# A change to a kernel

A Trainium2 kernel in Tile for eight cores. Each change is traced through the code before it is run; then its result is given, and at the end why.

## The inputs

From the reference program:

~~~python
D_MODEL = 2048
BATCH = 1
SEQ = 256
DEPTH = 1
HEAD_DIM = 128
N_ATT_HEADS = 8
N_KV_GROUPS = 2
HEADS_PER_GROUP = N_ATT_HEADS // N_KV_GROUPS
ATT_WIDTH = N_ATT_HEADS * HEAD_DIM
KV_WIDTH = N_KV_GROUPS * HEAD_DIM
N_CONV_GROUPS = 8
CONV_WIDTH = N_CONV_GROUPS * HEAD_DIM
MIX_WIDTH = ATT_WIDTH + CONV_WIDTH
N_MIX_GROUPS = N_ATT_HEADS + N_CONV_GROUPS
N_BRANCH = 3
CMP_BLOCK = 32
CMP_STRIDE = 16
CMP_HIDDEN = 512
SLC_BLOCK = 64
N_SELECT = 16
WINDOW = 512
Q_BLOCK = 128
CONV_K = 3
PEER_HEADS = 8
N_KEYS = 128
N_EXPERTS = N_KEYS * N_KEYS
PEER_QDIM = 256
PEER_HALF = PEER_QDIM // 2
PEER_TOPK = 16
TOKEN_CHUNK = 128
ALPHA = (2.0 * DEPTH) ** 0.25
BETA = (8.0 * DEPTH) ** -0.25
LN_EPS = 1e-5
RMS_EPS = 1e-6
NEG_INF = -1e30
FORCE_BONUS = 1e4
SPLIT_SIZES = (ATT_WIDTH, KV_WIDTH, KV_WIDTH, KV_WIDTH, KV_WIDTH, KV_WIDTH, KV_WIDTH,
               N_ATT_HEADS * N_BRANCH, CONV_WIDTH, CONV_WIDTH, CONV_WIDTH)
IN_WIDTH = sum(SPLIT_SIZES)
~~~

The reference program's inputs, by name, type and shape, before any split over the cores:

~~~text
x: bfloat16 [1, 256, 2048]
w_in: bfloat16 [1, 2048, 5656]
cmp_k_pos: bfloat16 [1, 32, 128]
cmp_k_w1: bfloat16 [1, 4096, 512]
cmp_k_b1: bfloat16 [1, 512]
cmp_k_w2: bfloat16 [1, 512, 128]
cmp_v_pos: bfloat16 [1, 32, 128]
cmp_v_w1: bfloat16 [1, 4096, 512]
cmp_v_b1: bfloat16 [1, 512]
cmp_v_w2: bfloat16 [1, 512, 128]
conv_w: bfloat16 [1, 3, 1024]
head_norm_g: bfloat16 [1, 2048]
w_out: bfloat16 [1, 2048, 2048]
ln1_g: bfloat16 [1, 2048]
ln1_b: bfloat16 [1, 2048]
w_query: bfloat16 [1, 2048, 2048]
sub_keys: bfloat16 [1, 8, 2, 128, 128]
expert_u: bfloat16 [1, 16384, 2048]
expert_v: bfloat16 [1, 16384, 2048]
ln2_g: bfloat16 [1, 2048]
ln2_b: bfloat16 [1, 2048]
~~~

## The kernel

This version passes the check below. Parts that the changes do not touch are left out, as marked.

~~~python
import contextlib
import concourse.bass as bass
from concourse import mybir
from concourse.masks import make_identity
BF = mybir.dt.bfloat16
FH = mybir.dt.float16
F32 = mybir.dt.float32
I32 = mybir.dt.int32
U32 = mybir.dt.uint32
A = mybir.AluOpType
AF = mybir.ActivationFunctionType
AX = mybir.AxisListType
GRP = [list(range(8))]
ALL = ("core_a", "core_b", "hbm")
ALPHA = 2.0 ** 0.25
NEG = -1e30
def input_shard_spec():
    return {
        "cmp_k_w1": (None, ALL, None),
        "cmp_v_w1": (None, ALL, None),
        "conv_w": (None, None, ALL),
        "w_out": (None, None, ALL),
        "ln1_g": (None, ALL),
        "ln1_b": (None, ALL),
        "w_query": (None, None, ALL),
        "sub_keys": (None, ALL, None, None, None),
        "expert_u": (None, ALL, None),
        "expert_v": (None, ALL, None),
    }
def kernel(tc, ins, outs):
    nc = tc.nc
    V, S, P, T, Y = nc.vector, nc.scalar, nc.gpsimd, nc.tensor, nc.sync
    out = outs[0]
    ds = bass.ds
    with contextlib.ExitStack() as es:
        C = es.enter_context(tc.sbuf_pool(name="const", bufs=1))
        M = es.enter_context(tc.sbuf_pool(name="main", bufs=1))
        ET = mybir.EngineType
        es.enter_context(tc.manual_schedule(engines={ET.SP, ET.PE, ET.DVE, ET.Activation}))
        PA = es.enter_context(tc.psum_pool(name="pa", bufs=4))
        PT = es.enter_context(tc.psum_pool(name="pt", bufs=2))
        PY = es.enter_context(tc.psum_pool(name="py", bufs=1))
        def pa(shape=(128, 512), dt=F32):
            return PA.tile(list(shape), dt, tag="a", name="pa")
        def pt(shape, dt):
            return PT.tile(list(shape), dt, tag="t", name="pt")
        def after(late, early):
            tc.add_manual_dep(late.ins, early.ins.name, mybir.DependencyInfo(mybir.DependencyClass.Sync, mybir.DependencyReason.DATA), reason="load pacing")
        def allgather(dst, src, pat):
            with tc.collective(replica_groups=GRP, shared_outs=[dst], sems=1) as cc:
                n = cc.remote_dma_broadcast_einops(dst, src, remote_sem=cc.sems[0], repeat=pat)
                cc.wait_inc(cc.sems[0], n, acquire=[dst])
        def gather(k, dst, src, pat):
            n = cc.remote_dma_broadcast_einops(dst, src, remote_sem=cc.sems[k], repeat=pat)
            cc.wait_inc(cc.sems[k], n, acquire=[dst])
        pY = Y.partition_id()
        pV = V.partition_id()
        pS = S.partition_id()
        S.preload_act_table_set("natural_log_exp_and_others")
        UTp = es.enter_context(tc.sbuf_pool(name="utp", bufs=1))
        UST = es.enter_context(tc.sbuf_pool(name="ust", bufs=6))
        E = tc.sbuf_pool(name="early", bufs=1)
        E2 = E.__enter__()
        eoff = [0]
        def etile(shape, name, dt=BF):
            t = UTp.tile(shape, dt, name=name, offset=eoff[0])
            n = 2
            for d in shape[1:]:
                n *= d
            eoff[0] += n
            return t
        x = etile([128, 2, 2048], "x")
        for i in range(2):
            Y.dma_start(out=x[:, i, :], in_=ins["x"][0, i * 128:(i + 1) * 128, :])
        w_in = ins["w_in"][0].rearrange("(k p) c -> p k c", p=128)
        loads = {}
        def wload(off, n, name):
            t = etile([128, 16, n], name)
            loads[name] = Y.dma_start(out=t[:], in_=w_in[:, :, ds(off, n)])
            return t
        wkv = wload(pY * 256 + 1024, 256, "wkv")
        wq_ = wload(pY * 128, 128, "wq_")
        w1 = []
        for nm in ("cmp_k_w1", "cmp_v_w1"):
            t = etile([128, 4, 512], "t_" + nm)
            Y.dma_start(out=t[:], in_=ins[nm][0].rearrange("(q d) c -> d q c", d=128))
            w1.append(t)
        wu = wload(pY * 128 + 2584, 128, "wu")
        w2 = []
        for nm in ("cmp_k_w2", "cmp_v_w2"):
            t = E2.tile([128, 4, 128], BF, name="t_" + nm)
            Y.dma_start(out=t[:], in_=ins[nm][0].rearrange("(q d) c -> d q c", d=128))
            w2.append(t)
        wgc = wload(pY * 128 + 4632, 128, "wgc")
        wgb = wload(pY * 128 + 3608, 128, "wgb")
        wo = M.tile([128, 16, 256], BF, name="wo", tag="S2")
        Y.dma_start(out=wo[:], in_=ins["w_out"][0].rearrange("(k p) c -> p k c", p=128))
        skr = E2.tile([128, 2, 128], BF, name="skr")
        Y.dma_start(out=skr[:], in_=ins["sub_keys"][0, 0].rearrange("h k c -> k h c"))
        wqr = M.tile([128, 16, 256], BF, name="wqr", tag="S3")
        Y.dma_start(out=wqr[:], in_=ins["w_query"][0].rearrange("(k p) c -> p k c", p=128))
        KV = etile([128, 8, 2, 256], "KV", FH)
        PHA = etile([62, 8, 512], "PHA", FH)
        GA = E2.tile([24, 8, 256], FH, name="GA")
        MX = M.tile([128, 16, 256], FH, name="MX", tag="S4")
        SA = E2.tile([8, 512], FH, name="SA")
        HT = M.tile([128, 16, 256], FH, name="HT", tag="S5")
        RA = C.tile([128, 6, 8, 16], FH, name="RA")
        cst = contextlib.ExitStack()
        cc = cst.enter_context(tc.collective(replica_groups=GRP, shared_outs=[KV[:], PHA[:], GA[:], MX[:], SA[:], HT[:], RA[:]], sems=8))
        U = ins["expert_u"][0]
        UB, ULD, UT = {}, {}, []
        gate_of = {}
        def u_load(n):
            if n >= 32:
                return
            e, h = n // 2, n % 2
            UB[n] = UST.tile([128, 1024], BF, name="ut")
            ULD[n] = Y.dma_start(out=UB[n][:], in_=U[e * 128:(e + 1) * 128, h * 1024:(h + 1) * 1024])
            if n in gate_of:
                after(ULD[n], gate_of[n])
            elif n >= 4:
                after(ULD[n], ULD[n - 4])
        udone = [0]
        def uh(cnt, engs="VS"):
            for c in range(cnt):
                n = udone[0]
                if n >= 32:
                    return
                udone[0] += 1
                e, h = n // 2, n % 2
                if n not in UB:
                    u_load(n)
                if h == 0:
                    UT.append(UTp.tile([128, 16, 128], BF, name=f"UT{e}", offset=e * 4096))
                psx = pt([128, 8, 128], BF)
                for k in range(8):
                    T.transpose(psx[:, k, :], UB[n][:, k * 128:(k + 1) * 128], idb[:])
                (V.tensor_copy if engs[c % len(engs)] == "V" else S.copy)(UT[e][:, h * 8:(h + 1) * 8, :], psx[:])
        idb = C.tile([128, 128], BF, name="idb")
        make_identity(nc, idb[:])
        bias = E2.tile([128, 2, 256], F32, name="bias")
        P.iota(bias[:], pattern=[[-128, 2], [1, 256]], base=0, channel_multiplier=-1, allow_small_or_imprecise_dtypes=True)
        biasc = E2.tile([128, 2, 16], F32, name="biasc")
        P.iota(biasc[:], pattern=[[-256, 2], [32, 16]], base=31, channel_multiplier=-2, allow_small_or_imprecise_dtypes=True)
        rowv = E2.tile([128, 1], F32, name="rowv")
        P.memset(rowv[:], 1.0)
        P.affine_select(out=rowv[:], in_=rowv[:], pattern=[[0, 1]], compare_op=A.is_ge, fill=0.0, base=-31, channel_multiplier=1)
        iot = C.tile([128, 80], F32, name="iot")
        P.iota(iot[:], pattern=[[1, 80]], base=0, channel_multiplier=0, allow_small_or_imprecise_dtypes=True)
        ioc = M.tile([128, 128], FH, name="ioc")
        P.iota(ioc[:], pattern=[[1, 128]], base=0, channel_multiplier=0, allow_small_or_imprecise_dtypes=True)
        bi = E2.tile([128, 128], I32, name="bi")
        P.iota(bi[:], pattern=[[1, 128]], base=128, channel_multiplier=-1)
        bi2 = E2.tile([128, 16], I32, name="bi2")
        P.iota(bi2[:], pattern=[[1, 16]], base=128, channel_multiplier=-1)
        hO = M.tile([128, 2, 4, 4, 32], FH, name="hO")
        P.memset(hO[:], 0.0)
        idh = C.tile([128, 128], FH, name="idh")
        V.tensor_copy(idh[:], idb[:])
        ones_b = C.tile([128, 128], BF, name="ones_b")
        V.memset(ones_b[:], 1.0)
        ones_h = E2.tile([128, 1], FH, name="ones_h")
        V.memset(ones_h[:], 1.0)
        c256 = E2.tile([128, 1], FH, name="c256")
        V.memset(c256[:], 1.0 / 256)
        c8 = E2.tile([8, 128], FH, name="c8")
        V.memset(c8[:], 1.0 / 8)
        e5 = C.tile([128, 1], F32, name="e5")
        V.memset(e5[:], 1e-5)
        e6 = C.tile([128, 1], F32, name="e6")
        V.memset(e6[:], 1e-6)
        one = C.tile([128, 1], F32, name="one")
        V.memset(one[:], 1.0)
        slt = E2.tile([128, 8], F32, name="slt")
        r16 = E2.tile([128, 8], F32, name="r16")
# ... lines 177 to 179 left out
        slope = E2.tile([128, 1], F32, name="slope")
        V.tensor_copy(slope[:], slt[:, ds(pV, 1)])
        p16 = C.tile([128, 1], F32, name="p16")
        V.tensor_copy(p16[:], r16[:, ds(pV, 1)])
        V.tensor_scalar(bias[:], bias[:], slope[:], None, A.mult)
        P.affine_select(out=bias[:], in_=bias[:], pattern=[[128, 2], [-1, 256]], compare_op=A.is_ge, fill=NEG, base=0, channel_multiplier=1)
        V.tensor_scalar(biasc[:], biasc[:], slope[:], 0.5, A.mult, A.mult)
        P.affine_select(out=biasc[:], in_=biasc[:], pattern=[[128, 2], [-16, 16]], compare_op=A.is_ge, fill=NEG, base=-31, channel_multiplier=1)
        blk = C.tile([128, 128], F32, name="blk")
        bif = E2.tile([128, 128], F32, name="bif")
        V.tensor_scalar(bi[:], bi[:], 31, None, A.bitwise_and)
        V.tensor_copy(bif[:], bi[:])
        V.tensor_scalar(blk[:], bif[:], 0.0, 1.0 / 2048, A.is_equal, A.mult)
        bif16 = E2.tile([128, 16], F32, name="bif16")
        V.tensor_scalar(bi2[:], bi2[:], 15, None, A.bitwise_and)
        V.tensor_copy(bif16[:], bi2[:])
        fold = C.tile([128, 32], FH, name="fold")
        V.memset(fold[:], 0.0)
        V.tensor_scalar(fold[:, 0:16], bif16[:], 0.0, None, A.is_equal)
        sel = E2.tile([62, 2, 15], FH, name="sel")
        for j in range(2):
            V.tensor_copy(sel[:, j, :], idh[0:62, ds(pV // 4 * 15 + 32 * j, 15)])
        gs = E2.tile([24, 3], FH, name="gs")
        V.tensor_copy(gs[:], idh[0:24, ds(pV * 3, 3)])
        PH = E2.tile([62, 512], FH, name="PH")
        V.memset(PH[:], 0.0)
        z = E2.tile([128, 258], F32, name="z")
        V.memset(z[:, 0:2], 0.0)
        xT = M.tile([128, 16, 256], BF, name="xT", tag="S1")
        for i in range(2):
            for h in range(2):
                ps = pt([128, 8, 128], BF)
                for k in range(8):
                    T.transpose(ps[:, k, :], x[:, i, (h * 8 + k) * 128:(h * 8 + k + 1) * 128], idb[:])
                eng = S.copy if h == 0 else V.tensor_copy
                eng(xT[:, h * 8:(h + 1) * 8, i * 128:(i + 1) * 128], ps[:])
        rows = E2.tile([24, 128], BF, name="rows")
        posr = E2.tile([64, 128], BF, name="posr")
        wg = E2.tile([128, 2, 24], BF, name="wg")
        S.dma_start(out=wg[:], in_=ins["w_in"][0, ds(pS * 256, 256), 2560:2584].rearrange("(k p) c -> p k c", p=128))
        S.dma_start(out=posr[0:32, :], in_=ins["cmp_k_pos"][0])
        S.dma_start(out=posr[32:64, :], in_=ins["cmp_v_pos"][0])
        S.dma_start(out=rows[0:3, :], in_=ins["conv_w"][0])
        S.dma_start(out=rows[3:4, :], in_=ins["head_norm_g"][0:1, ds(pS * 128, 128)])
        S.dma_start(out=rows[4:5, :], in_=ins["head_norm_g"][0:1, ds(pS * 128 + 1024, 128)])
        S.dma_start(out=rows[5:9, :], in_=ins["cmp_k_b1"][0].rearrange("(b p) -> b p", p=128))
        S.dma_start(out=rows[9:13, :], in_=ins["cmp_v_b1"][0].rearrange("(b p) -> b p", p=128))
        S.dma_start(out=rows[13:15, :], in_=ins["ln1_g"][0].rearrange("(b p) -> b p", p=128))
        S.dma_start(out=rows[15:17, :], in_=ins["ln1_b"][0].rearrange("(b p) -> b p", p=128))
        def warm(n):
            ps = pa()
            for _ in range(n):
                T.matmul(ps[:], lhsT=ones_b[:], rhs=xT[:, 0:2, :].rearrange("p a t -> p (a t)"), start=True, stop=True)
        warm(8)
        def projT(w):
            ps = pa()
            for k in range(16):
                T.matmul(ps[:, 0:256], lhsT=w[:, k, :], rhs=xT[:, k, :], start=k == 0, stop=k == 15)
            return ps
        kvo = E2.tile([128, 2, 256], FH, name="kvo")
# ... lines 240 to 243 left out
        xo = E2.tile([128, 2, 256], BF, name="xo")
# ... lines 245 to 248 left out
        go = E2.tile([24, 256], FH, name="go")
# ... lines 250 to 254 left out
        vec = C.tile([128, 17], F32, name="vec")
        V.tensor_copy(vec[:], prow[:, 0:17])
        posT = E2.tile([128, 64], F32, name="posT")
        V.tensor_copy(posT[:], prow[:, 32:96])
        pos4 = E2.tile([128, 2, 4], F32, name="pos4")
        V.tensor_copy(pos4[:], posT[:].rearrange("p (j s) -> p j s", j=2)[:, :, ds(pV * 4, 4)])
        qT = E2.tile([128, 256], FH, name="qT")
# ... lines 262 to 264 left out
        blk4 = E2.tile([128, 2, 4, 2, 15], FH, name="blk4")
# ... lines 266 to 270 left out
        vT = E2.tile([128, 2, 256], FH, name="vT")
# ... lines 272 to 274 left out
        for b in range(2):
            t = E2.tile([128, 256], FH, name=f"kT{b}")
# ... lines 277 to 285 left out
        vN = E2.tile([128, 2, 256], FH, name="vN")
# ... lines 287 to 298 left out
        gate = E2.tile([128, 2, 3], F32, name="gate")
# ... lines 300 to 304 left out
        W_ = []
        nm = E2.tile([128, 2, 3], F32, name="nm")
        sm = E2.tile([128, 2, 3], F32, name="smm")
        for i in range(2):
            n = 128 * (i + 1)
            sc = E2.tile([128, 2, n], F32, name=f"sc{i}")
            V.tensor_tensor(sc[:], scp[i][:, 0:2 * n].rearrange("p (b n) -> p b n", b=2), bias[:, i:i + 1, 0:n].to_broadcast([128, 2, n]), A.add)
            V.tensor_reduce(nm[:, i, 0:2], sc[:], AX.X, A.max, negate=True)
            Pm = E2.tile([128, 2 * n], FH, name=f"Pm{i}")
# ... lines 314 to 319 left out
        co = E2.tile([128, 2, 3], F32, name="co")
# ... lines 321 to 323 left out
        for i in range(2):
# ... lines 325 to 332 left out
            pT = E2.tile([128, 4, 128], FH, name=f"pT{i}")
# ... lines 334 to 336 left out
        us = E2.tile([128, 256], F32, name="us")
# ... lines 338 to 342 left out
        xh = E2.tile([128, 4, 2, 15], F32, name="xh")
        V.tensor_tensor(xh[:], px[:, 0:120].rearrange("p (c j n) -> p c j n", c=4, j=2),
                        vec[:, 5:13].rearrange("p (j c) -> p c j", j=2).unsqueeze(3).to_broadcast([128, 4, 2, 15]), A.add)
        gu = E2.tile([128, 4, 2, 15], F32, name="gu")
# ... lines 347 to 349 left out
        ge = E2.tile([128, 4, 2, 15], F32, name="ge")
# ... lines 351 to 353 left out
        HS = E2.tile([128, 4, 2, 15], FH, name="HS")
        V.tensor_tensor(HS[:], xh[:], ge[:], A.mult)
        for i in range(2):
            nb = i + 1
            o = PY.tile([128, 512], F32, name=f"yp{i}")
# ... lines 359 to 363 left out
        kcT = E2.tile([128, 16], FH, name="kcT")
        vcN = E2.tile([16, 128], FH, name="vcN")
# ... lines 366 to 375 left out
        scc = E2.tile([128, 2, 16], F32, name="scc")
        V.tensor_tensor(scc[:, :, 0:15], pc[:, 0:32].rearrange("p (i n) -> p i n", i=2)[:, :, 0:15], biasc[:, :, 0:15], A.add)
        V.tensor_reduce(nm[:, :, 2:3].rearrange("p i o -> p (i o)"), scc[:, :, 0:15], AX.X, A.max, negate=True)
        Pc = E2.tile([128, 2, 16], FH, name="Pc")
# ... lines 380 to 388 left out
        pTc = E2.tile([16, 2, 128], FH, name="pTc")
# ... lines 390 to 392 left out
        sq = E2.tile([128, 256], BF, name="sq")
# ... lines 394 to 398 left out
        rsA = E2.tile([128, 256], F32, name="rsA")
        S.activation(rsA[:], ssA[:, 0:256], AF.Ln, scale=1.0 / 128, bias=e6[:])
        S.activation(rsA[:], rsA[:], AF.Exp, scale=-0.5)
        cy = E2.tile([128, 256], F32, name="cy")
        V.tensor_scalar(cy[:], z[:, 0:256], vec[:, 0:1], None, A.mult)
        V.scalar_tensor_tensor(out=cy[:], in0=z[:, 1:257], scalar=vec[:, 1:2], in1=cy[:], op0=A.mult, op1=A.add)
        V.scalar_tensor_tensor(out=cy[:], in0=z[:, 2:258], scalar=vec[:, 2:3], in1=cy[:], op0=A.mult, op1=A.add)
        mixA = E2.tile([128, 256], FH, name="mixA")
        for i in range(2):
            V.scalar_tensor_tensor(out=mixA[:, i * 128:(i + 1) * 128], in0=oT[i][:, 0:128], scalar=vec[:, 3:4], in1=rsA[:, i * 128:(i + 1) * 128], op0=A.mult, op1=A.mult)
        V.tensor_tensor(cy[:], psb[:, 0:256], cy[:], A.mult)
        sqC = E2.tile([128, 256], BF, name="sqC")
        S.activation(sqC[:], cy[:], AF.Square)
        ssC = pa()
        T.matmul(ssC[:, 0:256], lhsT=ones_b[:], rhs=sqC[:], start=True, stop=True)
        rsC = E2.tile([128, 256], F32, name="rsC")
        S.activation(rsC[:], ssC[:, 0:256], AF.Ln, scale=1.0 / 128, bias=e6[:])
        S.activation(rsC[:], rsC[:], AF.Exp, scale=-0.5)
        mixC = E2.tile([128, 256], FH, name="mixC")
        V.scalar_tensor_tensor(out=mixC[:], in0=cy[:], scalar=vec[:, 4:5], in1=rsC[:], op0=A.mult, op1=A.mult)
        gather(3, MX[:, 0:8, :], mixA[:], "R p t -> S p R t")
        gather(7, MX[:, 8:16, :], mixC[:], "R p t -> S p R t")
        uh(4, "VS")
        yh = E2.tile([128, 2, 256], FH, name="yh")
        ysq = E2.tile([128, 2, 256], FH, name="ysq")
        yp = [PY.tile([128, 512], F32, name=f"yp{b}") for b in range(2)]
# ... lines 425 to 431 left out
        for b in range(2):
            V.scalar_tensor_tensor(out=yh[:, b, :], in0=xo[:, b, :], scalar=ALPHA, in1=yp[b][:, 0:256], op0=A.mult, op1=A.add)
            S.activation(ysq[:, b, :], yh[:, b, :], AF.Square, scale=0.0625)
        for n in range(4, 8):
# ... lines 436 to 442 left out
        st = E2.tile([1, 512], FH, name="st")
        V.tensor_copy(st[:, 0:256], pst[0:1, 0:256])
        S.copy(st[:, 256:512], pst2[0:1, 0:256])
        gather(4, SA[:], st[:], "R o f -> S (R o) f")
        uh(1, "V")
        pss = pa()
        gate_of[8] = T.matmul(pss[:], lhsT=c8[:], rhs=SA[:], start=True, stop=True)
        m2 = E2.tile([128, 256], F32, name="m2")
        S.activation(m2[:], pss[:, 0:256], AF.Square)
        y = E2.tile([128, 2, 256], F32, name="y")
        V.tensor_tensor(y[:, 0, :], yh[:, 0, :], pss[:, 0:256], A.subtract)
        var = E2.tile([128, 256], F32, name="var")
        V.tensor_tensor(var[:], pss[:, 256:512], m2[:], A.subtract)
        S.activation(var[:], var[:], AF.Ln, bias=e5[:])
        S.activation(var[:], var[:], AF.Exp, scale=-0.5)
        V.tensor_tensor(y[:, 1, :], yh[:, 1, :], pss[:, 0:256], A.subtract)
        for n in range(8, 12):
            u_load(n)
        hT = E2.tile([128, 2, 256], FH, name="hT")
        for b in range(2):
            V.scalar_tensor_tensor(out=y[:, b, :], in0=y[:, b, :], scalar=vec[:, 13 + b:14 + b], in1=var[:], op0=A.mult, op1=A.mult)
            if b == 0:
                S.activation(hT[:, b, :], y[:, b, :], AF.Identity, bias=vec[:, 15 + b:16 + b])
            else:
                V.tensor_scalar(hT[:, b, :], y[:, b, :], vec[:, 15 + b:16 + b], None, A.add)
        gather(5, HT[:].rearrange("p (r b) t -> p r b t", b=2), hT[:], "R p b t -> S p R b t")
        skT = C.tile([128, 2, 128], BF, name="skT")
        psk = pt([128, 2, 128], BF)
        for hf in range(2):
            T.transpose(psk[:, hf, :], skr[:, hf, :], idb[:])
        V.tensor_copy(skT[:], psk[:])
        uh(6, "VS")
        pqT = E2.tile([128, 2, 256], FH, name="pqT")
        for hf in range(2):
            ps = pa()
            for k in range(16):
                ev = T.matmul(ps[:, 0:256], lhsT=wqr[:, k, hf * 128:(hf + 1) * 128], rhs=HT[:, k, :], start=k == 0, stop=k == 15)
                gate_of[12] = gate_of.get(12, ev)
            (V.tensor_copy if hf == 0 else S.copy)(pqT[:, hf, :], ps[:, 0:256])
            if hf == 0:
                for n in range(12, 16):
                    u_load(n)
        psq = PY.tile([128, 2, 2, 128], F32, name="yp0")
        gA = M.tile([128, 16, 256], FH, name="gA", tag="S1")
        def a_blk(e):
            ps = pa()
            for k in range(16):
                T.matmul(ps[:, 0:256], lhsT=UT[e][:, k, :], rhs=HT[:, k, :], start=k == 0, stop=k == 15)
            S.activation(gA[:, e, :], ps[:, 0:256], AF.Gelu_apprx_tanh)
        for i in range(2):
            for hf in range(2):
                T.matmul(psq[:, i, hf, :], lhsT=pqT[:, hf, i * 128:(i + 1) * 128], rhs=skT[:, hf, :], start=True, stop=True)
        scs = M.tile([128, 2, 2, 128], F32, name="scs", tag="S3")
        for i in range(2):
            (V.tensor_copy if i == 0 else S.copy)(scs[:, i], psq[:, i])
        E.__exit__(None, None, None)
        VP = es.enter_context(tc.sbuf_pool(name="vp", bufs=1, reuse_waits="tile"))
        Vq = [VP.tile([128, 16, 512], BF, name=f"Vq{q}") for q in range(4)]
        vl = []
        def v_load(cnt):
            for _ in range(cnt):
                n = len(vl)
                if n >= 16:
                    return
                q, g = n // 4, n % 4
                d = Y.dma_start(out=Vq[q][:, g * 4:(g + 1) * 4, :], in_=ins["expert_v"][0].rearrange("(e p) d -> p e d", p=128)[:, g * 4:(g + 1) * 4, q * 512:(q + 1) * 512])
                if n > 2:
                    after(d, vl[n - 3])
                vl.append(d)
        g2 = C.tile([128, 512], BF, name="g2")
        b2 = C.tile([128, 512], BF, name="b2")
        RECT = ((0, 2, 16), (2, 2, 5), (4, 12, 3))
        NC_ = sum(n * m for _, n, m in RECT)
        TK = M.tile([128, 2, 1024], F32, name="TK", tag="S2")
        best = C.tile([128, 2, 16], F32, name="best")
        code = C.tile([128, 2, 16], F32, name="code")
        def topk_ops(i):
            pos = [0]
            def tk(n, dt=F32):
                v = TK[:, i, pos[0]:pos[0] + n]
                pos[0] += n
                return v if dt == F32 else v.bitcast(dt)
            ops = []
            v16 = tk(32).rearrange("p (a b) -> p a b", a=2)
            i16 = tk(32, U32).rearrange("p (a b) -> p a b", a=2)
            if16 = tk(32).rearrange("p (a b) -> p a b", a=2)
            s2_ = [tk(128), tk(128)]
            sv = [scs[:, i, hf, :] for hf in range(2)]
            for st_ in range(5):
                for hf in range(2):
                    lo, hi = v16[:, hf, 0:8], v16[:, hf, 8:16]
                    ops.append((lambda hf=hf, lo=lo: V.max(lo, sv[hf]),
                                lambda hf=hf, lo=lo: V.max_index(i16[:, hf, 0:8], lo, sv[hf]),
                                lambda hf=hf, lo=lo: V.match_replace(s2_[hf], lo, sv[hf], -3e38),
                                lambda hf=hf, hi=hi: V.max(hi, s2_[hf]),
                                lambda hf=hf, hi=hi: V.max_index(i16[:, hf, 8:16], hi, s2_[hf]))[st_])
            ops.append(lambda: V.tensor_copy(if16, i16))
            ops.append(lambda: V.tensor_scalar(if16[:, 0, :], if16[:, 0, :], 128.0, None, A.mult))
            cand = tk(NC_)
            cidx = tk(NC_)
            for dst, src in ((cand, v16), (cidx, if16)):
                o = 0
                for a0, na, nb in RECT:
                    ops.append(lambda dst=dst, src=src, o=o, a0=a0, na=na, nb=nb: V.tensor_tensor(
                        dst[:, o:o + na * nb].rearrange("p (a b) -> p a b", b=nb),
                        src[:, 0, a0:a0 + na].unsqueeze(2).to_broadcast([128, na, nb]),
                        src[:, 1:2, 0:nb].to_broadcast([128, na, nb]), A.add))
                    o += na * nb
            bi16 = tk(16, U32)
            c2 = tk(NC_)
            bf_ = tk(16)
            ops.append(lambda: V.max(best[:, i, 0:8], cand))
            ops.append(lambda: V.max_index(bi16[:, 0:8], best[:, i, 0:8], cand))
            ops.append(lambda: V.match_replace(c2, best[:, i, 0:8], cand, -3e38))
            ops.append(lambda: V.max(best[:, i, 8:16], c2))
            ops.append(lambda: V.max_index(bi16[:, 8:16], best[:, i, 8:16], c2))
            ops.append(lambda: V.tensor_copy(bf_, bi16))
            jk = tk(NC_ * 2, FH)
            for k in range(16):
                ops.append(lambda k=k: V.scalar_tensor_tensor(out=jk[:, (k % 4) * NC_:(k % 4 + 1) * NC_], in0=iot[:, 0:NC_], scalar=bf_[:, k:k + 1], in1=cidx,
                                                              op0=A.is_equal, op1=A.mult, accum_out=code[:, i, k:k + 1]))
            return ops
        steps = [f for pair in zip(topk_ops(0), topk_ops(1)) for f in pair]
        res = C.tile([128, 6, 16], FH, name="res")
        bs = C.tile([128, 2, 16], F32, name="bs")
        def topk_run(n):
            for f in steps[:n]:
                f()
            del steps[:n]
        def topk_finish():
            ci = C.tile([128, 2, 16], I32, name="ci")
            cj = C.tile([128, 2, 16], I32, name="cj")
            zs = C.tile([128, 2], F32, name="zs")
            V.tensor_copy(ci[:], code[:])
            V.tensor_scalar(cj[:], ci[:], 127, None, A.bitwise_and)
            V.tensor_scalar(ci[:], ci[:], 7, None, A.logical_shift_right)
            V.tensor_reduce(zs[:], bs[:], AX.X, A.add)
            V.tensor_copy(res[:, 2:4, :], cj[:])
            V.tensor_copy(res[:, 0:2, :], ci[:])
            V.reciprocal(zs[:], zs[:])
            V.tensor_tensor(res[:, 4:6, :], bs[:], zs[:].unsqueeze(2).to_broadcast([128, 2, 16]), A.mult)
            gather(6, RA[:], res[:], "R p q k -> S p q R k")
        oh2 = {}
        I2 = {}
        OH1 = {}
        def oh_prep():
            OH1[0] = oh1 = M.tile([128, 2, 128, 16], FH, name="oh1", tag="S2")
            ptr = pt([128, 6, 128], FH)
            for q in range(6):
                T.transpose(ptr[:, q, :], RA[:, q, :, :].rearrange("p r k -> p (r k)"), idh[:])
            TI = C.tile([128, 6, 128], FH, name="TI")
            V.tensor_copy(TI[:], ptr[:])
            i2 = C.tile([128, 2, 128, 2], FH, name="i2")
            V.tensor_copy(i2[:], TI[:, 2:4, :].unsqueeze(3).to_broadcast([128, 2, 128, 2]))
            i1 = C.tile([128, 2, 128, 2], FH, name="i1")
            V.tensor_scalar(i1[:], TI[:, 0:2, :].unsqueeze(3).to_broadcast([128, 2, 128, 2]), p16[:], None, A.subtract)
            gd = C.tile([128, 2, 128, 2], FH, name="gd")
            S.copy(gd[:], TI[:, 4:6, :].unsqueeze(3).to_broadcast([128, 2, 128, 2]))
            for i in range(2):
                o4 = oh1[:, i].rearrange("p t (j b) -> p t j b", b=2)
                V.tensor_tensor(o4, i1[:, i].unsqueeze(2).to_broadcast([128, 128, 8, 2]), ioc[:, 0:16].rearrange("p (j b) -> p j b", b=2).unsqueeze(1).to_broadcast([128, 128, 8, 2]), A.is_equal)
                P.tensor_tensor(o4, o4, gd[:, i].unsqueeze(2).to_broadcast([128, 128, 8, 2]), A.mult)
            I2[0] = i2
        def oh_main(i, g):
            oh2[i, g] = UTp.tile([128, 16, 128], FH, name=f"oh2_{i}_{g}", offset=(i * 8 + g) * 4096)
            V.tensor_tensor(oh2[i, g][:].rearrange("p t (c b) -> p t c b", b=2), I2[0][:, i, g * 16:(g + 1) * 16, :].unsqueeze(2).to_broadcast([128, 16, 64, 2]),
                            ioc[:].rearrange("p (c b) -> p c b", b=2).unsqueeze(1).to_broadcast([128, 16, 64, 2]), A.is_equal)
        Wt = M.tile([128, 2, 16, 128], FH, name="Wt", tag="S3")
        def gphase(i, c):
            ps = pa()
            pv = ps[:].rearrange("p (t j) -> p t j", j=16)
            for t in range(32):
                tt = c * 32 + t
                T.matmul(pv[:, t, :], lhsT=oh2[i, tt // 16][:, tt % 16, :], rhs=OH1[0][:, i, tt, :], start=True, stop=True)
            V.tensor_tensor(Wt[:, i, :, c * 32:(c + 1) * 32], ps[:].rearrange("p (t j) -> p j t", j=16), gA[:, :, i * 128 + c * 32:i * 128 + (c + 1) * 32], A.mult)
        def residual():
            for i in range(2):
                V.tensor_scalar(hO[:, i, :, :, 0:16].rearrange("p kk q s -> p q kk s"), HT[:, :, ds(pV * 16 + i * 128, 16)].rearrange("p (q kk) s -> p q kk s", kk=4), ALPHA, None, A.mult)
        def out_mm(i, q, k, last=False):
            ps = pa()
            for e in range(16):
                T.matmul(ps[:], lhsT=Wt[:, i, e, :], rhs=Vq[q][:, e, :], start=e == 0, stop=e == 15)
            po = M.tile([128, 512], FH, name="po", tag="po", bufs=4)
            if last:
                V.tensor_copy(po[:, 0:256], ps[:, 0:256])
                S.copy(po[:, 256:512], ps[:, 256:512])
            else:
                S.copy(po[:], ps[:])
            return cc.remote_dma_broadcast_einops(DR[:, i, q, :], po[:], remote_sem=cc.sems[k], rearrange="R (S s) f -> S (R s) f")
        def tail_res(i):
            yps = PY.tile([128, 512], F32, name=f"yp{i}")
            for kk in range(4):
                T.matmul(yps[:, kk * 128:(kk + 1) * 128], lhsT=hO[:, i, kk].rearrange("p q s -> p (q s)"), rhs=idh[:], start=kk == 0, stop=False)
            return yps
        def tail_sum(i, yps, qs):
            for q in qs:
                T.matmul(yps[q * 32:(q + 1) * 32, :], lhsT=fold[:], rhs=DR[:, i, q, :], start=False, stop=True)
        def tail_stat(i, yps):
            yy = M.tile([128, 512], FH, name="yy", bufs=2)
            ss = C.tile([128, 2], F32, name="ss", bufs=2)
            V.tensor_scalar(yy[:], yps[:], 1.0, 0.0, A.mult, A.add, accum_out=ss[:, 0:1])
            sqj = M.tile([128, 512], BF, name="sqj", bufs=1)
            S.activation(sqj[:], yps[:], AF.Square, accum_out=ss[:, 1:2])
            return yy, ss
        def tail_out(i, yy, ss, k):
            p2 = pa()
            T.matmul(p2[:, 0:2], lhsT=blk[:], rhs=ss[:], start=True, stop=True)
            mu = C.tile([128, 2], F32, name="mu", bufs=2)
            V.tensor_copy(mu[:], p2[:, 0:2])
            vr = C.tile([128, 1], F32, name="vr", bufs=2)
            V.scalar_tensor_tensor(out=vr[:], in0=mu[:, 0:1], scalar=mu[:, 0:1], in1=mu[:, 1:2], op0=A.mult, op1=A.subtract)
            S.activation(vr[:], vr[:], AF.Ln, bias=e5[:], scale=-1.0)
            S.activation(vr[:], vr[:], AF.Exp, scale=-0.5)
            V.tensor_scalar(yy[:], yy[:], mu[:, 0:1], vr[:], A.subtract, A.mult)
            V.tensor_tensor(yy[:], yy[:], g2[:], A.mult)
            ob = M.tile([128, 512], BF, name="ob", bufs=2)
            V.tensor_tensor(ob[:], yy[:], b2[:], A.add)
            tot = 0
            for q in range(4):
                tot += cc.remote_dma_broadcast_einops(FO[i][q * 32:q * 32 + 16, :, :], ob[q * 32:q * 32 + 16, :], remote_sem=cc.sems[k], repeat="R p f -> S p R f")
            return tot
        def store(i):
            for q in range(4):
                (Y if q % 2 or i == 0 else S).dma_start(
                    out=out[0, i * 128:(i + 1) * 128, q * 512:(q + 1) * 512].rearrange("(r s) f -> s r f", s=16),
                    in_=FO[i][q * 32:q * 32 + 16, :, :])
        per = (len(steps) + 5) // 6
        exp_at = 2 * 24
        done = 0
        for e in range(6):
            a_blk(e)
            uh(2, "SV")
            v_load(1)
            k = min(per, len(steps))
            if done < exp_at <= done + k:
                topk_run(exp_at - done)
                V.tensor_tensor(bs[:], best[:], best[:, :, 0:1].to_broadcast([128, 2, 16]), A.subtract)
                S.activation(bs[:], bs[:], AF.Exp)
                topk_run(k - (exp_at - done))
            else:
                topk_run(k)
            done += k
        topk_finish()
        cst.close()
        for e in range(6, 8):
            a_blk(e)
            uh(2, "SV")
            v_load(1)
        residual()
        oh_prep()
        for e in range(8, 16):
            a_blk(e)
            uh(2, "SS")
            v_load(1)
            oh_main(0, e - 8)
            if e >= 9:
                oh_main(1, e - 9)
        for q in range(4):
            for t, nm in ((g2, "ln2_g"), (b2, "ln2_b")):
                Y.dma_start(out=t[q * 32:(q + 1) * 32, :], in_=ins[nm][0:1, q * 512:(q + 1) * 512].to_broadcast([32, 512]))
        S.preload_act_table_set("natural_log_exp_and_others")
        gphase(0, 0)
        oh_main(1, 7)
        for c in range(1, 4):
            gphase(0, c)
        for c in range(4):
            gphase(1, c)
        DR = M.tile([128, 2, 4, 512], FH, name="DR", tag="S4")
        FO = [M.tile([128, 8, 512], BF, name=f"FO{i}", tag=("S5", "S2")[i]) for i in range(2)]
        cc = cst.enter_context(tc.collective(replica_groups=GRP, shared_outs=[DR[:], FO[0][:], FO[1][:]], sems=5))
        n0 = sum(out_mm(0, q, 0) for q in range(4))
        cc.wait_inc(cc.sems[0], n0, acquire=[DR[:, 0]])
        y0 = tail_res(0)
        y1 = tail_res(1)
        na = out_mm(1, 0, 1)
        tail_sum(0, y0, range(4))
        t0 = tail_stat(0, y0)
        na += out_mm(1, 1, 1)
        f0 = tail_out(0, *t0, 3)
        na += out_mm(1, 2, 1)
        nb = out_mm(1, 3, 2, last=True)
        cc.wait_inc(cc.sems[3], f0, acquire=[FO[0][:]])
        store(0)
        cc.wait_inc(cc.sems[1], na, acquire=[DR[:, 1, 0:3]])
        tail_sum(1, y1, range(3))
        cc.wait_inc(cc.sems[2], nb, acquire=[DR[:, 1, 3]])
        tail_sum(1, y1, [3])
        t1 = tail_stat(1, y1)
        f1 = tail_out(1, *t1, 4)
        cc.wait_inc(cc.sems[4], f1, acquire=[FO[1][:]])
        store(1)
        cst.close()
~~~

## The check

Each version is built for the chip and then run in the instruction-level simulator with its race detector on. The run must end, and the outputs must be finite and agree with the reference within bounds. A version can fail by a data race, a semaphore race, a deadlock, NaN or inf, wrong values, a read of memory that it has not written, or a refusal by the build. The simulator fills memory that was never written with NaN and refuses most reads of bytes that still belong to an earlier tile. Tile gives a tile its slot at its first write; tiles of one tag take their slots in the order in which the code first writes them, while other ready work may be reordered; a deadlock over slots is found when the kernel is built. The race detector takes semaphore waits and drains, with what follows from them, as order. Queue order serves between TensorE's matmuls and transposes, except in the row-tile case below; on another engine it does not order a compute instruction's write after an earlier compute instruction's read, whatever the distance. It also counts as data races, when nothing orders them, two engines on one PSUM bank and 32-partition quadrant, reads included; two matmuls from different row tiles of one tiling mode into one bank and quadrant; and two Pool instructions in which different Q7 cores both read or both write the same 16 partitions, the cores being counted from each operand's start partition. A wait on an engine's compute instruction covers its earlier compute instructions. Most reads of SBUF or PSUM bytes last written under another tensor's name are refused, padding included.

## Change 1, to the kernel above

~~~diff
--- before.py
+++ after.py
@@ -14,6 +14,8 @@
 ALL = ("core_a", "core_b", "hbm")
 ALPHA = 2.0 ** 0.25
 NEG = -1e30
+RECT = ((0, 2, 16), (2, 2, 5), (4, 12, 3))
+NC_ = sum(n * m for _, n, m in RECT)
 def input_shard_spec():
     return {
         "cmp_k_w1": (None, ALL, None),
@@ -146,10 +148,15 @@
         rowv = E2.tile([128, 1], F32, name="rowv")
         P.memset(rowv[:], 1.0)
         P.affine_select(out=rowv[:], in_=rowv[:], pattern=[[0, 1]], compare_op=A.is_ge, fill=0.0, base=-31, channel_multiplier=1)
-        iot = C.tile([128, 80], F32, name="iot")
-        P.iota(iot[:], pattern=[[1, 80]], base=0, channel_multiplier=0, allow_small_or_imprecise_dtypes=True)
         ioc = M.tile([128, 128], FH, name="ioc")
         P.iota(ioc[:], pattern=[[1, 128]], base=0, channel_multiplier=0, allow_small_or_imprecise_dtypes=True)
+        kio = C.tile([128, 128], I32, name="kio")
+        P.iota(kio[:], pattern=[[1, 128]], base=0, channel_multiplier=0)
+        cio = C.tile([128, NC_], I32, name="cio")
+        o_ = 0
+        for a0, na, nb in RECT:
+            P.iota(cio[:, o_:o_ + na * nb].rearrange("p (a b) -> p a b", b=nb), pattern=[[16, na], [1, nb]], base=a0 * 16, channel_multiplier=0)
+            o_ += na * nb
         bi = E2.tile([128, 128], I32, name="bi")
         P.iota(bi[:], pattern=[[1, 128]], base=128, channel_multiplier=-1)
         bi2 = E2.tile([128, 16], I32, name="bi2")
@@ -483,6 +490,7 @@
                 for n in range(12, 16):
                     u_load(n)
         psq = PY.tile([128, 2, 2, 128], F32, name="yp0")
+        scs = M.tile([128, 2, 2, 128], F32, name="scs", tag="S3")
         gA = M.tile([128, 16, 256], FH, name="gA", tag="S1")
         def a_blk(e):
             ps = pa()
@@ -492,9 +500,7 @@
         for i in range(2):
             for hf in range(2):
                 T.matmul(psq[:, i, hf, :], lhsT=pqT[:, hf, i * 128:(i + 1) * 128], rhs=skT[:, hf, :], start=True, stop=True)
-        scs = M.tile([128, 2, 2, 128], F32, name="scs", tag="S3")
-        for i in range(2):
-            (V.tensor_copy if i == 0 else S.copy)(scs[:, i], psq[:, i])
+        V.scalar_tensor_tensor(out=scs[:].bitcast(I32), in0=psq[:].bitcast(I32), scalar=-128, in1=kio[:].unsqueeze(1).unsqueeze(1).to_broadcast([128, 2, 2, 128]), op0=A.bitwise_and, op1=A.bitwise_or)
         E.__exit__(None, None, None)
         VP = es.enter_context(tc.sbuf_pool(name="vp", bufs=1, reuse_waits="tile"))
         Vq = [VP.tile([128, 16, 512], BF, name=f"Vq{q}") for q in range(4)]
@@ -511,77 +517,67 @@
                 vl.append(d)
         g2 = C.tile([128, 512], BF, name="g2")
         b2 = C.tile([128, 512], BF, name="b2")
-        RECT = ((0, 2, 16), (2, 2, 5), (4, 12, 3))
-        NC_ = sum(n * m for _, n, m in RECT)
-        TK = M.tile([128, 2, 1024], F32, name="TK", tag="S2")
+        TK = M.tile([128, 1024], F32, name="TK", tag="S2")
+        tkp = [0]
+        def tk(n, dt=F32):
+            w = n if dt in (F32, I32) else n // 2
+            v = TK[:, tkp[0]:tkp[0] + w]
+            tkp[0] += w
+            return v if dt == F32 else v.bitcast(dt)
+        v16 = tk(64).rearrange("p (h i k) -> p h i k", h=2, i=2)
+        key = tk(64, I32)
+        kf = tk(64, FH).rearrange("p (c a) -> p c a", a=16)
+        s2_ = tk(512).rearrange("p (i h c) -> p i h c", i=2, h=2)
+        cand = tk(2 * NC_).rearrange("p (i c) -> p i c", i=2)
         best = C.tile([128, 2, 16], F32, name="best")
-        code = C.tile([128, 2, 16], F32, name="code")
-        def topk_ops(i):
-            pos = [0]
-            def tk(n, dt=F32):
-                v = TK[:, i, pos[0]:pos[0] + n]
-                pos[0] += n
-                return v if dt == F32 else v.bitcast(dt)
-            ops = []
-            v16 = tk(32).rearrange("p (a b) -> p a b", a=2)
-            i16 = tk(32, U32).rearrange("p (a b) -> p a b", a=2)
-            if16 = tk(32).rearrange("p (a b) -> p a b", a=2)
-            s2_ = [tk(128), tk(128)]
-            sv = [scs[:, i, hf, :] for hf in range(2)]
-            for st_ in range(5):
-                for hf in range(2):
-                    lo, hi = v16[:, hf, 0:8], v16[:, hf, 8:16]
-                    ops.append((lambda hf=hf, lo=lo: V.max(lo, sv[hf]),
-                                lambda hf=hf, lo=lo: V.max_index(i16[:, hf, 0:8], lo, sv[hf]),
-                                lambda hf=hf, lo=lo: V.match_replace(s2_[hf], lo, sv[hf], -3e38),
-                                lambda hf=hf, hi=hi: V.max(hi, s2_[hf]),
-                                lambda hf=hf, hi=hi: V.max_index(i16[:, hf, 8:16], hi, s2_[hf]))[st_])
-            ops.append(lambda: V.tensor_copy(if16, i16))
-            ops.append(lambda: V.tensor_scalar(if16[:, 0, :], if16[:, 0, :], 128.0, None, A.mult))
-            cand = tk(NC_)
-            cidx = tk(NC_)
-            for dst, src in ((cand, v16), (cidx, if16)):
-                o = 0
-                for a0, na, nb in RECT:
-                    ops.append(lambda dst=dst, src=src, o=o, a0=a0, na=na, nb=nb: V.tensor_tensor(
-                        dst[:, o:o + na * nb].rearrange("p (a b) -> p a b", b=nb),
-                        src[:, 0, a0:a0 + na].unsqueeze(2).to_broadcast([128, na, nb]),
-                        src[:, 1:2, 0:nb].to_broadcast([128, na, nb]), A.add))
-                    o += na * nb
-            bi16 = tk(16, U32)
-            c2 = tk(NC_)
-            bf_ = tk(16)
-            ops.append(lambda: V.max(best[:, i, 0:8], cand))
-            ops.append(lambda: V.max_index(bi16[:, 0:8], best[:, i, 0:8], cand))
-            ops.append(lambda: V.match_replace(c2, best[:, i, 0:8], cand, -3e38))
-            ops.append(lambda: V.max(best[:, i, 8:16], c2))
-            ops.append(lambda: V.max_index(bi16[:, 8:16], best[:, i, 8:16], c2))
-            ops.append(lambda: V.tensor_copy(bf_, bi16))
-            jk = tk(NC_ * 2, FH)
-            for k in range(16):
-                ops.append(lambda k=k: V.scalar_tensor_tensor(out=jk[:, (k % 4) * NC_:(k % 4 + 1) * NC_], in0=iot[:, 0:NC_], scalar=bf_[:, k:k + 1], in1=cidx,
-                                                              op0=A.is_equal, op1=A.mult, accum_out=code[:, i, k:k + 1]))
-            return ops
-        steps = [f for pair in zip(topk_ops(0), topk_ops(1)) for f in pair]
+        ab = C.tile([128, 64], I32, name="ab")
+        abp = C.tile([128, 64, 2], FH, name="abp")
+        eq = M.tile([128, 64, 16], FH, name="eq", tag="po", bufs=4)
+        eq2 = M.tile([128, 64, 8], FH, name="eq2", tag="po", bufs=4)
         res = C.tile([128, 6, 16], FH, name="res")
         bs = C.tile([128, 2, 16], F32, name="bs")
+        zs = C.tile([128, 2], F32, name="zs")
+        ih = [(i, h) for i in range(2) for h in range(2)]
+        steps = [lambda i=i, h=h: V.max(v16[:, h, i, 0:8], scs[:, i, h, :]) for i, h in ih]
+        steps += [lambda i=i, h=h: V.match_replace(s2_[:, i, h, :], v16[:, h, i, 0:8], scs[:, i, h, :], -3e38) for i, h in ih]
+        steps += [lambda i=i, h=h: V.max(v16[:, h, i, 8:16], s2_[:, i, h, :]) for i, h in ih]
+        o_ = 0
+        for a0, na, nb in RECT:
+            steps.append(lambda o=o_, a0=a0, na=na, nb=nb: V.tensor_tensor(
+                cand[:, :, o:o + na * nb].rearrange("p i (a b) -> p i a b", b=nb),
+                v16[:, 0, :, a0:a0 + na].unsqueeze(3).to_broadcast([128, 2, na, nb]),
+                v16[:, 1, :, 0:nb].unsqueeze(2).to_broadcast([128, 2, na, nb]), A.add))
+            o_ += na * nb
+        steps.append(lambda: V.scalar_tensor_tensor(out=cand.bitcast(I32), in0=cand.bitcast(I32), scalar=-256, in1=cio[:].unsqueeze(1).to_broadcast([128, 2, NC_]), op0=A.bitwise_and, op1=A.bitwise_or))
+        c2 = s2_.rearrange("p i h c -> p i (h c)")[:, :, 0:NC_]
+        steps += [lambda i=i: V.max(best[:, i, 0:8], cand[:, i, :]) for i in range(2)]
+        steps += [lambda i=i: V.match_replace(c2[:, i, :], best[:, i, 0:8], cand[:, i, :], -3e38) for i in range(2)]
+        steps += [lambda i=i: V.max(best[:, i, 8:16], c2[:, i, :]) for i in range(2)]
+        def topk_exp():
+            V.tensor_tensor(bs[:], best[:], best[:, :, 0:1].to_broadcast([128, 2, 16]), A.subtract)
+            S.activation(bs[:], bs[:], AF.Exp)
+        steps.append(topk_exp)
+        bi_ = best[:].rearrange("p i k -> p (i k)").bitcast(I32)
+        steps += [lambda: V.tensor_scalar(ab[:, 0:32], bi_, 4, 15, A.logical_shift_right, A.bitwise_and),
+                  lambda: V.tensor_scalar(ab[:, 32:64], bi_, 15, None, A.bitwise_and),
+                  lambda: V.tensor_scalar(key, v16.rearrange("p h i k -> p (h i k)").bitcast(I32), 127, None, A.bitwise_and),
+                  lambda: V.tensor_copy(abp[:], ab[:].unsqueeze(2).to_broadcast([128, 64, 2])),
+                  lambda: V.tensor_copy(kf.rearrange("p c a -> p (c a)"), key),
+                  lambda: V.tensor_tensor(eq[:].rearrange("p c (a b) -> p c a b", b=2), abp[:].unsqueeze(2).to_broadcast([128, 64, 8, 2]),
+                                          ioc[:, 0:16].rearrange("p (a b) -> p a b", b=2).unsqueeze(1).to_broadcast([128, 64, 8, 2]), A.is_equal),
+                  lambda: V.tensor_tensor(eq[:].rearrange("p (c k) a -> p c k a", k=16), eq[:].rearrange("p (c k) a -> p c k a", k=16),
+                                          kf.unsqueeze(2).to_broadcast([128, 4, 16, 16]), A.mult),
+                  lambda: V.tensor_tensor(eq2[:], eq[:, :, 0:8], eq[:, :, 8:16], A.add),
+                  lambda: V.tensor_tensor(eq2[:, :, 0:4], eq2[:, :, 0:4], eq2[:, :, 4:8], A.add),
+                  lambda: V.tensor_tensor(eq2[:, :, 0:2], eq2[:, :, 0:2], eq2[:, :, 2:4], A.add),
+                  lambda: V.tensor_tensor(res[:, 0:4, :].rearrange("p q k -> p (q k)"), eq2[:, :, 0:1].rearrange("p c a -> p (c a)"), eq2[:, :, 1:2].rearrange("p c a -> p (c a)"), A.add),
+                  lambda: V.tensor_reduce(zs[:], bs[:], AX.X, A.add),
+                  lambda: V.reciprocal(zs[:], zs[:]),
+                  lambda: V.tensor_tensor(res[:, 4:6, :], bs[:], zs[:].unsqueeze(2).to_broadcast([128, 2, 16]), A.mult)]
         def topk_run(n):
             for f in steps[:n]:
                 f()
             del steps[:n]
-        def topk_finish():
-            ci = C.tile([128, 2, 16], I32, name="ci")
-            cj = C.tile([128, 2, 16], I32, name="cj")
-            zs = C.tile([128, 2], F32, name="zs")
-            V.tensor_copy(ci[:], code[:])
-            V.tensor_scalar(cj[:], ci[:], 127, None, A.bitwise_and)
-            V.tensor_scalar(ci[:], ci[:], 7, None, A.logical_shift_right)
-            V.tensor_reduce(zs[:], bs[:], AX.X, A.add)
-            V.tensor_copy(res[:, 2:4, :], cj[:])
-            V.tensor_copy(res[:, 0:2, :], ci[:])
-            V.reciprocal(zs[:], zs[:])
-            V.tensor_tensor(res[:, 4:6, :], bs[:], zs[:].unsqueeze(2).to_broadcast([128, 2, 16]), A.mult)
-            gather(6, RA[:], res[:], "R p q k -> S p q R k")
         oh2 = {}
         I2 = {}
         OH1 = {}
@@ -666,43 +662,35 @@
                 (Y if q % 2 or i == 0 else S).dma_start(
                     out=out[0, i * 128:(i + 1) * 128, q * 512:(q + 1) * 512].rearrange("(r s) f -> s r f", s=16),
                     in_=FO[i][q * 32:q * 32 + 16, :, :])
-        per = (len(steps) + 5) // 6
-        exp_at = 2 * 24
-        done = 0
-        for e in range(6):
-            a_blk(e)
-            uh(2, "SV")
-            v_load(1)
-            k = min(per, len(steps))
-            if done < exp_at <= done + k:
-                topk_run(exp_at - done)
-                V.tensor_tensor(bs[:], best[:], best[:, :, 0:1].to_broadcast([128, 2, 16]), A.subtract)
-                S.activation(bs[:], bs[:], AF.Exp)
-                topk_run(k - (exp_at - done))
-            else:
-                topk_run(k)
-            done += k
-        topk_finish()
-        cst.close()
-        for e in range(6, 8):
-            a_blk(e)
-            uh(2, "SV")
-            v_load(1)
-        residual()
-        oh_prep()
-        for e in range(8, 16):
+        per = (len(steps) + 2) // 3
+        for e in range(3):
             a_blk(e)
             uh(2, "SS")
             v_load(1)
-            oh_main(0, e - 8)
-            if e >= 9:
-                oh_main(1, e - 9)
+            topk_run(per)
+        gather(6, RA[:], res[:], "R p q k -> S p q R k")
+        cst.close()
+        residual()
+        for e in range(3, 6):
+            a_blk(e)
+            uh(2, "VS")
+            v_load(1)
+        oh_prep()
+        todo = [(i, g) for i in range(2) for g in range(8)]
+        for e in range(6, 16):
+            a_blk(e)
+            uh(2, "SS")
+            v_load(1)
+            for _ in range(2):
+                if todo and todo[0][0] * 8 + todo[0][1] <= e - 1:
+                    oh_main(*todo.pop(0))
         for q in range(4):
             for t, nm in ((g2, "ln2_g"), (b2, "ln2_b")):
                 Y.dma_start(out=t[q * 32:(q + 1) * 32, :], in_=ins[nm][0:1, q * 512:(q + 1) * 512].to_broadcast([32, 512]))
         S.preload_act_table_set("natural_log_exp_and_others")
         gphase(0, 0)
-        oh_main(1, 7)
+        for it in todo:
+            oh_main(*it)
         for c in range(1, 4):
             gphase(0, c)
         for c in range(4):
~~~

### Trace

1. Hunks in order.
 - `RECT` and `NC_` move to module level.
 - `iot` goes. `kio` (I32 [128,128]) and `cio` (I32 [128,NC_]) are filled by Pool iotas.
 - The `scs` tile call (tag S3) moves up. One V instruction now evacuates `psq` and packs key indices.
 - `TK` shrinks to [128,1024]. `ab` and `abp` join C; `eq` and `eq2` join tag `po`. The top-k list is rewritten and `topk_finish`, `code`, `ci`, `cj` are removed.
 - The expert loop is regrouped 3 + 3 + 10; `gather(6)`, `cst.close()`, `residual`, `oh_prep` and the `oh_main` calls of block 0 move earlier.

2. `NC_` = 2·16 + 2·5 + 12·3 = 78. The `cio` pieces cover columns 0-31, 32-41 and 42-77, with values (a0+a)·16+b. The largest a is 4+11 = 15, so each code fits 8 bits. All 78 columns are written before V reads them. All these iotas start at partition 0, so each Q7 core keeps its own 16 partitions.

3. Is `iot` still read? Its printed uses sat in the removed `jk` lambdas. Lines 177 to 179 fill `slt` and `r16` and are left out, so they are not used as evidence either way.

4. The packing reads `psq[:].bitcast(I32)`, ANDs with -128 and ORs in `kio`. It has one PSUM input, one SBUF input and a 4-byte SBUF output. The Trainium skill's scalar-operand page says bit-vector mode passes raw lanes and takes an immediate as a raw 32-bit pattern, so -128 clears exactly seven bits and 0-127 fills them. The dims 2,2 of both `psq` and `scs` are contiguous and the broadcast has step 0 on both, so the shape is equivalent to 4×128. The removed S copy was the only other reader of this bank, leaving just PE then V.

5. `scs` is first written only at that V line, although its tile call moved. In S3 the first writes run `wqr`, `scs`, `Wt`. The last reads of `wqr` are the pqT matmuls, which feed `psq`; V therefore waits on nothing that comes later.

6. `TK` columns: `v16` 64, `key` 64, `kf` 32 words (64 fp16), `s2_` 512, `cand` 156. The sum is 828 of 1024. Does `c2`, a view of `s2_`, destroy live values? It is written by the second pair of `match_replace` steps, after the four `V.max(v16[..., 8:16], s2_...)` steps were traced. The views share the name TK, so Tile records the write-after-read and supplies the wait.

7. Index arithmetic. `v16` is laid out (h, i, k), so `kf` has c = 2h+i. `ab[:, 0:32]` holds a for (i,k) and `ab[:, 32:64]` holds b. `eq` row c·16+k compares the rank with 0..15 and multiplies by `kf[c]`. For c=0 the result is the first-half key of token block 0; for c=3, the second-half key of block 1. `res[:, 0:4]` gets q = c, which matches the old order (0:2 from the shift, 2:4 from the mask).

8. The reduction 16→8→4→2→1 adds one nonzero integer ≤127, exact in fp16. Free dims are 64×8×2 and 4×16×16, three each. Every element of `eq` and of `eq2` read later was written by a full-width op first.

9. Are wrong values possible? Scores lose seven low bits and sums eight, roughly 2^-16 and 2^-15 relative. `qT`, `HT` and `pqT` are already fp16, with coarser rounding. Index bits make each row's values distinct. Negative sums stay finite, and the AND/OR never touches the exponent. The softmax differences shift by a negligible amount.

10. Step count: 4+4+4+3+1+2+2+2+1+14 = 37. `per` = 39//3 = 13, and the three passes run 13, 13, 11. All of `res` is written before `gather(6)`: q 0:4 and q 4:6. `topk_exp` is step index 22, run at e=1; V's use of `bs` at the end waits for S's Exp through Tile's dependence.

11. `uh` calls stay at two per e, as before, with 16 passes, so `UT[e]` exists when `a_blk(e)` uses it; only the copying engine changes. `v_load` runs 3+3+10 = 16 times, filling all of `Vq`.

12. `oh2` index j = 8i+g lies on the bytes of `UT[j]`, guarded by j ≤ e-1. At e=6: j 0,1. At e=10: j 8,9 with limit 9. At e=11: only j=10, as 11 > 10. At e=15: j=14. `todo` then holds (1,7), issued after `gphase(0, 0)` and after `a_blk(15)`. `gphase(0,0)` needs j 0 and 1, already there; `gphase(1,3)` needs j 14 and 15, both traced earlier. V's wait on PE's `a_blk(e-1)` points backwards, so no cycle arises.

13. The removed `topk_finish` carried the wait on sems[6]; `gather(6, ...)` now stands at loop end with the same `wait_inc(..., acquire=[dst])`. `cst.close()` follows it, and `oh_prep` reads `RA` later still. `residual` still reads `HT` after the close, with `hO` memset long before. sems[6] retains one use.

14. Tag S2: `wo`, `TK`, `oh1`, `FO[1]`. `oh1` is first written by V in `oh_prep`, after every TK read is traced. Tag `po`: `eq`, `eq2`, then eight `po` tiles; the third and fourth take the free slots and the fifth follows `eq`, whose last reader was V. No holder waits for its successor.

15. Space: `po` slots go from 1024 to 2048 bytes, so the sum is tight.
 - C, padded to 32: idb, idh, ones_b 768; RA 1536; e5, e6, one, p16 128; kio 512; cio 320; blk 512; fold 64; vec 96; skT 512; g2, b2 2048; best 128; ab, abp 512; res 192; bs 128; zs 32; TI 1536; i2, i1, gd 3072; ss, mu, vr 192. That is 12288.
 - M: five S tags 40960; ioc 256; hO 2048; po 8192; yy 2048; sqj 1024; ob 2048. That is 56576.
 - UTp 65536, UST 12288, VP 65536.
 - Total 212224 against about 208 KiB, leaving about 600 bytes. The printed E2 tiles sum well below VP's 65536.

16. Weighing: no race, unwritten read or slot cycle emerged. The residual risks are the margin of about 600 bytes and acceptance of a negative integer immediate in the bitwise `scalar_tensor_tensor`. The riskiest access is `oh2` over the `UT` bytes, closed by `todo[0][0] * 8 + todo[0][1] <= e - 1`. The forecast is that the version passes.

Verdict before the run: it passes the check (chance of passing: 77 in 100).

### Result

The version was refused by the build.

~~~text
AssertionError: scalar_tensor_tensor: in1 lowers to [[128, 128], [0, 2], [0, 2], [1, 128]], which has 3 free dimensions of more than one element; the compiler back end takes at most two besides the partition dimension (contiguous dimensions merge: slice or rearrange the operand so that they do, or issue one scalar_tensor_tensor per outer index) (the compiler back end: "ScalarTensorTensor instruction requires 2D or 3D inputs")
~~~

## Trying a fix

The message names `in1` of a `scalar_tensor_tensor`: `[128, 128]` is the partition dimension, and `[0, 2], [0, 2], [1, 128]` are three free ones, where two are allowed. The new packing line makes them: `kio` has one free row of 128, and its two `unsqueeze(1)` calls, broadcast to `[128, 2, 2, 128]`, add two step-0 dimensions. `psq` and `scs` are contiguous over their 2, 2 and 128, but the two broadcast dimensions were not merged in the lowering. The repair has to give `kio` a single broadcast dimension of 4 and view the output and `in0` in the same shape, `(i h)` then 128. That keeps one instruction and the packed values. The other new `scalar_tensor_tensor` broadcasts `cio` once, to `[128, 2, NC_]`, so it stays within two.

~~~diff
--- before.py
+++ after.py
@@ -501,5 +501,5 @@
             for hf in range(2):
                 T.matmul(psq[:, i, hf, :], lhsT=pqT[:, hf, i * 128:(i + 1) * 128], rhs=skT[:, hf, :], start=True, stop=True)
-        V.scalar_tensor_tensor(out=scs[:].bitcast(I32), in0=psq[:].bitcast(I32), scalar=-128, in1=kio[:].unsqueeze(1).unsqueeze(1).to_broadcast([128, 2, 2, 128]), op0=A.bitwise_and, op1=A.bitwise_or)
+        V.scalar_tensor_tensor(out=scs[:].rearrange("p i h c -> p (i h) c").bitcast(I32), in0=psq[:].rearrange("p i h c -> p (i h) c").bitcast(I32), scalar=-128, in1=kio[:].unsqueeze(1).to_broadcast([128, 4, 128]), op0=A.bitwise_and, op1=A.bitwise_or)
         E.__exit__(None, None, None)
         VP = es.enter_context(tc.sbuf_pool(name="vp", bufs=1, reuse_waits="tile"))
~~~

`in1` now has the free dimensions 4 and 128, within the limit of two, and the two rearranged operands name the same elements in the same order. No space or order changes. The first refusal may have hidden later ones: the negative immediates -128 and -256, the tight total of 212224 bytes against about 212,800, or a shape in the new top-k steps. Their printed broadcasts on `tensor_tensor` have at most three free dimensions, as the passing kernel's do, so a pass is likelier than not. Chance of passing: 76 in 100.

The patched version passed the check.

The run confirms that `in1` with free dimensions 4 and 128 is accepted, with `-128`, `-256` and the whole top-k rewrite kept; the patched version was not run on a chip. The patch cures the fault for the check. It gives up nothing: `kio`, the packed values, the single instruction and the order stay as the change meant them. The single broadcast dimension was not the only repair, although the try says that the repair has to give `kio` one: the message also allows one `scalar_tensor_tensor` per outer index.

## Why change 1 failed

The rule that decides the case comes from the message: this instruction takes at most two free dimensions of more than one element per operand, counted after contiguous dimensions merge. The lowering shows that the two broadcast dimensions stayed apart. Before the change, the scores left `psq` through one copy per `i`, with no second input and no broadcast, so these lines never met the limit.

On a chip. The build refuses this version, so no program exists and nothing reaches a chip.

The trace in hindsight. Step 4 went wrong: "the broadcast has step 0 on both, so the shape is equivalent to 4×128". It took equal arithmetic to mean that the builder merges the dimensions, and did not ask how many free dimensions a `scalar_tensor_tensor` may have.

Step 8 did count free dimensions, "three each", but for `tensor_tensor`, which passed with them. The limit differs by instruction.

Step 16 placed the residual risk in the negative immediate and in space. The patched version keeps `-128`, `-256` and every tile and passes, so neither was a fault. The total of 212224 bytes holds on a recount. Step 3 left open whether `iot` is still read; the pass settles that it is not.

To carry over. When a change gives `scalar_tensor_tensor` a broadcast operand, count its free dimensions of more than one element: at most two may remain after contiguous ones merge, and adjacent step-0 dimensions should not be counted on to merge. Where the count is three because a repeat is split over two dimensions, write the repeat as one dimension and view the other operands to match, or issue one instruction per outer index.
